# A change to a kernel

A Trainium2 kernel in raw Bass. Each change is traced through the code before it is run; then its result is given, and at the end why.

## The inputs

From the reference program:

~~~python
D_MODEL = 1024
BATCH = 1
SEQ = 256
DEPTH = 1
ATT_HEADS = 8
ATT_HEAD_DIM = 64
ATT_QK_WIDTH = ATT_HEADS * 2 * ATT_HEAD_DIM
ATT_V_WIDTH = ATT_HEADS * 2 * ATT_HEAD_DIM
BLOCK_Q = 128
SSM_WIDTH = 512
SSM_GROUP = 16
SSM_GROUPS = SSM_WIDTH // SSM_GROUP
SSM_STATE = 64
DT_MIN = 0.001
DT_MAX = 0.1
N_BRANCH = 2
IN_WIDTH = 2 * ATT_QK_WIDTH + ATT_V_WIDTH + SSM_WIDTH + N_BRANCH * D_MODEL
N_GROUPS = 4
EXPERTS_PER_GROUP = 8
N_EXPERTS = N_GROUPS * EXPERTS_PER_GROUP
EXPERT_FF = 256
TOP_K_INNER = 2
PLE_DIM = 256
EPS = 1e-6
kernel_name = 'hybrid_s5_diffattn_hiermoe_ple'
~~~

The reference program's inputs, by name, type and shape:

~~~text
x: float32 [1, 256, 1024]
p: float32 [1, 1, 256, 256]
attn_norm_g: float32 [1, 1024]
w_in: float32 [1, 1024, 5632]
b_gate: float32 [1, 2048]
q_norm_g: float32 [1, 2, 64]
k_norm_g: float32 [1, 2, 64]
lam_qk: float32 [1, 4, 64]
subln_g: float32 [1, 128]
w_attn_up: float32 [1, 1024, 1024]
ssm_lam_re: float32 [1, 32, 64]
ssm_lam_im: float32 [1, 32, 64]
ssm_log_step: float32 [1, 32]
ssm_b_re: float32 [1, 32, 64, 16]
ssm_b_im: float32 [1, 32, 64, 16]
ssm_c_re: float32 [1, 32, 16, 64]
ssm_c_im: float32 [1, 32, 16, 64]
ssm_d: float32 [1, 32, 16]
w_glu: float32 [1, 512, 512]
b_glu: float32 [1, 512]
w_ssm_up: float32 [1, 512, 1024]
w_out: float32 [1, 1024, 1024]
ffn_norm_g: float32 [1, 1024]
w_router_group: float32 [1, 1024, 4]
b_router_group: float32 [1, 4]
w_router_expert: float32 [1, 4, 1024, 8]
b_router_expert: float32 [1, 4, 8]
w_exp_gate: float32 [1, 4, 8, 1024, 256]
w_exp_up: float32 [1, 4, 8, 1024, 256]
w_exp_down: float32 [1, 4, 8, 256, 1024]
ple_norm_g: float32 [1, 1024]
w_ple_gate: float32 [1, 1024, 1024]
w_ple: float32 [1, 256, 1024]
~~~

## The kernel

This version passes the check below. Parts that the changes do not touch are left out, as marked.

~~~python
from contextlib import ExitStack
import math
import numpy as np
import concourse.bass as bass
from concourse import mybir
F32 = mybir.dt.float32
F32R = mybir.dt.float32r
I32 = mybir.dt.int32
ALU = mybir.AluOpType
ACT = mybir.ActivationFunctionType
AX = mybir.AxisListType.X
P = 128
S = 256
T = S // P
D = 1024
KC = D // P
HEADS = 8
DH = 64
SSMW = 512
SG = 32
NST = 64
SH = 16
ST = SG * NST // P
HALF = 128
LEVELS = 7
NG = 4
NE = 8
FF = 256
EPS = 1e-6
LAM_INIT = 0.8 - 0.6 * math.exp(-0.3 * 0)
SCALE = DH ** -0.5
NEG = -1e30
GELU_C = 2.0 * math.sqrt(2.0 / math.pi)
ROUND = 1.5 * 2.0 ** 23
# ... lines 35 to 37 left out
NRAW = 8
NSPL = 4
AHEAD = 3
PIECE = 2048
P_U = 0
P_QKV = 2
P_G = 14
P_GLU = P_G + 6
P_UP = 23
P_AT = 25
P_WO = 29
P_PLE = 33
N_PRE = 34
PER_BLOCK = 3 * NE
TILE_AT = {6 + j: j for j in range(ST)}
YT_AT = {k + 3: j for k, j in TILE_AT.items()}
HALF_PIECES = 2 * (P_G - P_QKV)
QN_AT = {4 * i + 4: i for i in range(4)}
QT_AT = {4 * i + 8 + h: (i, h) for i in range(4) for h in range(2)}
G_U, G_Q, G_K, G_V, G_G, G_GLU, G_UP, G_AT, G_WO, G_PLE = 0, 1, 3, 5, (7, 8, 9, 11), 10, 12, 14, 16, 18
C_BG, C_LR, C_LI, C_BGLU, C_D, C_SUB, C_QG, C_KG, C_LS = 0, 16, 32, 48, 52, 56, 57, 58, 64
def moe_order():
    order = [("g", 0, 0), ("g", 0, 1)]
    for e in range(NE):
        if e + 1 < NE:
            order += [("g", e + 1, 0), ("g", e + 1, 1)]
        order.append(("d", e, 0))
    return order
MOE = moe_order()
class Steps:
    def __init__(self, eng, sem):
        self.eng, self.sem, self.n, self.base = eng, sem, 0, 0
    def add(self, ins):
        ins.then_inc(self.sem, 1)
        self.n += 1
        return ins
    def wait(self):
        self.eng.wait_ge(self.sem, self.base + self.n)
    def do(self, ins):
        self.add(ins)
        self.wait()
def build(nc, a, out):
    ctx = ExitStack()
    with ctx:
        def sb(name, shape, dt=F32, stack=None):
            return (stack or ctx).enter_context(nc.sbuf_tensor(name, shape, dt))
        def sem(name):
            return ctx.enter_context(nc.semaphore(name))
# ... lines 86 to 117 left out
        ohc = sb("ohc", [P, T, 8])
        wl8 = sb("wl8", [P, T, NE + 1])
        wc = sb("wc", [P, NE + 1])
        cnt = sb("cnt", [P, 8])
        plan = sb("plan", [P, 2], I32)
# ... lines 123 to 167 left out
        yl = sb("yl", [P, D], F32R, stack=p3)
        pm = sb("pm", [P, T, P], F32R, stack=p3)
        pT = sb("pT", [P, S], F32R, stack=p3)
        sg = sb("sg", [P, FF], stack=p3)
# ... lines 172 to 183 left out
        def psum(name, shape):
            return ctx.enter_context(nc.psum_tensor(name, shape, F32))
        pj = psum("pj", [P, 2, 1024])
        sc = psum("sc", [P, 2, 512])
        tp = psum("tp", [P, 512])
        ov = psum("ov", [P, 512])
        xt_banks0 = [pj[:, k // 2, 512 * (k % 2):512 * (k % 2) + 512] for k in range(4)]
        xt_banks = [sc[:, 0, :], sc[:, 1, :], tp[:], ov[:]]
        raw_in = [sem(f"raw_in{i}") for i in range(NRAW)]
        hi_done = sem("hi_done")
# ... lines 194 to 254 left out
        m_ptp = sem("m_ptp")
        m_pt, m_wc = sem("m_pt"), sem("m_wc")
        m_sig, m_act = sem("m_sig"), sem("m_act")
        m_tp, m_ach, m_acl = sem("m_tp"), sem("m_ach"), sem("m_acl")
        m_yh, m_yl = sem("m_yh"), sem("m_yl")
        m_sc, m_add = sem("m_sc"), sem("m_add")
        wl_done = sem("wl_done")
# ... lines 262 to 268 left out
        def level(i, part):
            L = 2 ** i
            c, s = (pw[:, r, i, :].unsqueeze(2).to_broadcast([P, ST, L]) for r in range(2))
            return L, c, s, ptab[:, 0, :, 0:L], ptab[:, 1, :, 0:L], ptab[:, part, :, L:2 * L]
        def full(eng, G):
            eng.wait_ge(piece_used, last_piece[G] + 1)
        def read_count(G):
            return G // 2 + 2
        w_in = a["w_in"][0].rearrange("(p h c) n -> h p c n", h=2, c=4)
        def cols(w, c0):
            return [w[h, :, :, c0:c0 + 512] for h in range(2)]
# ... lines 280 to 294 left out
        pre += [half for pair in zip(cols(wo_w, 0), cols(wo_w, 512)) for half in pair] + [pl_w]
        assert len(pre) == N_PRE
        ple = cols(pg_w, 0) + cols(pg_w, 512)
        wg_e = a["w_exp_gate"][0].rearrange("n e (p h c) f -> (n e) h p (c f)", h=2, c=4)
# ... lines 299 to 304 left out
        def _(sp):
            def load(i, halves, b=0):
                if i >= NRAW:
                    sp.wait_ge(piece_used, b * PER_BLOCK + (i - NRAW + 1))
                for dst, src in halves(raw[:, i % NRAW, :]):
                    sp.dma_start(dst, src).then_inc(raw_in[i % NRAW], 16)
            def plain(src):
                k = src.shape[1]
                def halves(slot):
                    d = slot.rearrange("p (c n) -> p c n", c=k)
                    return [(d[:, 0:k // 2], src[:, 0:k // 2]), (d[:, k // 2:], src[:, k // 2:])]
                return halves
            for t in range(T):
                sp.dma_start(xin[:, t], xd[:, t]).then_inc(x_in, 16)
            for n in range(N_PRE):
                load(n, plain(pre[n]))
                if n == 0:
# ... lines 322 to 332 left out
            def block_loads(b, group):
                for i, (kind, e, h) in enumerate(MOE):
                    ex = group * NE + e
                    def halves(slot):
                        d = slot.rearrange("p (w n) -> p w n", w=2)
                        if kind == "g":
                            return [(d[:, w], m[bass.ds(ex, 1), h].rearrange("a p n -> (a p) n"))
                                    for w, m in enumerate((wg_e, wu_e))]
                        s = wd_e[bass.ds(ex, 1)].rearrange("a p (w n) -> (a p) w n", w=2)
                        return [(d[:, w], s[:, w]) for w in range(2)]
                    load(N_PRE + i, halves, b)
            with sp.Fori(0, NG) as b:
                block_loads(b, b)
            sp.wait_ge(plan_done, 1)
            nb = sp.value_load(plan[0:1, 0:1], min_val=NG, max_val=NG + 1)
            gx = sp.value_load(plan[0:1, 1:2], min_val=0, max_val=NG - 1)
            with sp.If(nb > NG):
                block_loads(NG, gx)
            for j in range(4):
                load(N_PRE + j, plain(ple[j]), nb)
            for i in range(2):
                sp.wait_ge(o_ready, i + 1)
# ... lines 355 to 357 left out
        def _(pool):
# ... lines 359 to 375 left out
            def inv_root(ap, width, dim, done):
                st.do(g.tensor_scalar(ap, ap, 1.0 / dim, EPS, ALU.mult, ALU.add))
                g.tensor_tensor(ap, ap, half_c[:, 0:width], ALU.pow).then_inc(done, 1)
            pool.wait_ge(xsq, 1)
            inv_root(nrm[:, 0:2], 2, D, xrs)
            def rload(dst, src):
                pool.dma_start(dst, src).then_inc(router_in, 16)
# ... lines 383 to 401 left out
            def rotate_back(j):
                b = j % 2
                pool.wait_ge(scan_done, j + 1)
                if j >= 2:
                    pool.wait_ge(y_pe, j - 1)
                c, s = (ptab[:, i, j, :].unsqueeze(1).to_broadcast([P, 4, HALF]) for i in range(2))
                r4 = rr[:, b, :].rearrange("p (a t) -> p a t", a=4)
                st.add(g.tensor_tensor(so[:, b, :].rearrange("p (a t) -> p a t", a=4), r4, c, ALU.mult))
                st.do(g.tensor_tensor(pp2[:].rearrange("p (a t) -> p a t", a=4), r4, s, ALU.mult))
                g.tensor_tensor(so[:, b, 0:256], so[:, b, 0:256], pp2[:, 256:512], ALU.subtract)
                g.tensor_tensor(so[:, b, 256:512], so[:, b, 256:512], pp2[:, 0:256], ALU.add).then_inc(rot_done, 1)
                pool.wait_ge(rot_done, j + 1)
# ... lines 414 to 422 left out
            for i in (1, 2):
                pool.wait_ge(xsq, i + 1)
                inv_root(nrm[:, 2 * i:2 * i + 2], 2, D, xrs)
                if i == 1:
                    zeros = mask[:, 0:P]
                    for buf, done in ((yh, m_yh), (yl, m_yl)):
                        g.tensor_copy(buf[:].rearrange("p (c n) -> p c n", c=KC),
                                      zeros.unsqueeze(1).to_broadcast([P, KC, P])).then_inc(done, 1)
                    g.tensor_copy(pT[:].rearrange("p (t n) -> p t n", t=T),
                                  zeros.unsqueeze(1).to_broadcast([P, T, P])).then_inc(m_pt, 1)
        @block.scalar
        def _(act):
            e = nc.scalar
            st = Steps(act, act_step)
            def split_hi(i, b=0):
                act.wait_ge(raw_in[i % NRAW], b * (32 * PER_BLOCK // NRAW) + 32 * (i // NRAW + 1))
                if i >= NSPL:
                    act.wait_ge(piece_used, b * PER_BLOCK + (i - NSPL + 1))
                e.activation(whi[:, i % NSPL, :], raw[:, i % NRAW, :], ACT.Copy).then_inc(hi_done, 1)
# ... lines 442 to 455 left out
            def square_sums(dst, src, k, done):
                for t in range(T):
                    ins = e.activation(dst[:, t], src[:, t], ACT.Square, accum_out=nrm[:, k + t:k + t + 1])
                ins.then_inc(done, 1)
# ... lines 460 to 462 left out
            act.wait_ge(small_pe, 1)
            e.activation(col[:], ov[:, 0:80], ACT.Copy).then_inc(col_done, 1)
            act.wait_ge(col_done, 1)
            e.activation(subg[:], col[:, C_SUB:C_SUB + 1], ACT.Copy, scale=1.0 - LAM_INIT)
# ... lines 467 to 470 left out
            def chunks_hi(filled, banks, gain):
                for k, bank in enumerate(banks):
                    act.wait_ge(filled, k + 1)
                    for q in range(2):
                        c = 2 * k + q
                        e.activation(ah[:, c, :], bank[:, q * S:q * S + S], ACT.Copy,
                                     scale=gains[:, gain, c:c + 1]).then_inc(ah_done, 1)
# ... lines 478 to 483 left out
            act.wait_ge(pt_pe, 1)
            e.activation(pth[:], tp[:].rearrange("p (c s) -> p c s", c=2), ACT.Copy).then_inc(pth_done, 1)
            def u_evac():
                full(act, G_U)
                e.activation(uT[:].rearrange("p k s -> p (k s)"), pj[:, G_U % 2, :], ACT.Copy)\
                    .then_inc(pj_read[G_U % 2], 1)
            def qk_squares(i):
                full(act, G_Q + i)
                if i:
                    act.wait_ge(pj_read[(G_Q + i - 1) % 2], read_count(G_Q + i - 1))
                else:
                    act.wait_ge(bm_done, 1)
                for q in range(16):
                    ins = e.activation(qsq[:].rearrange("p t n -> p (t n)")[:, DH * q:DH * q + DH],
                                       pj[:, (G_Q + i) % 2, DH * q:DH * q + DH], ACT.Square,
                                       accum_out=nrm[:, 16 + q:17 + q])
                ins.then_inc(ssq_done, 1)
            def qk_norm(i):
                act.wait_ge(qk_rs, i + 1)
                if i:
                    act.wait_ge(qt_pe, 2 * i)
                src, dst = pj[:, (G_Q + i) % 2, :], qn[:].rearrange("p t n -> p (t n)")
                for q in range(16):
                    ins = e.activation(dst[:, DH * q:DH * q + DH], src[:, DH * q:DH * q + DH], ACT.Copy,
                                       scale=nrm[:, 16 + q:17 + q])
                ins.then_inc(pj_read[(G_Q + i) % 2], 1)
            def qt_evac(i, half):
                act.wait_ge(qt_pe, 2 * i + half + 1)
                h0 = 4 * (i % 2) + 2 * half
                gc = C_QG if i < 2 else C_KG
                e.activation((qT if i < 2 else kT)[:, h0:h0 + 2, :].rearrange("p h s -> p (h s)"), tp[:], ACT.Copy,
                             scale=col[:, gc:gc + 1]).then_inc(qt_done, 1)
            def v_evac(i):
                G = G_V + i
                full(act, G)
                e.activation(v[:, :, 512 * i:512 * i + 512], pj[:, G % 2, :].rearrange("p (t n) -> p t n", t=2),
                             ACT.Copy).then_inc(pj_read[G % 2], 1)
            def g_evac(i):
                G = G_G[i]
                full(act, G)
                for b in range(4):
                    ins = e.activation(gT[:, 4 * i + b, :], pj[:, G % 2, b * S:b * S + S], ACT.Identity,
                                       bias=col[:, C_BG + 4 * i + b:C_BG + 4 * i + b + 1])
                ins.then_inc(pj_read[G % 2], 1)
# ... lines 528 to 531 left out
            for n in range(P_QKV, P_G):
                split_hi(n + AHEAD)
                if n == P_QKV + 1:
                    act.wait_ge(b_pe, 1)
# ... lines 536 to 546 left out
            for j in range(HEADS + 3):
                if j < HEADS + 2:
                    split_hi(P_G + j + AHEAD)
                if j >= 3:
                    act.wait_ge(ot_pe, j - 2)
                    e.activation(oh[:, j - 3, :], tp[:, 0:S], ACT.Copy, scale=subg[:, 0:1]).then_inc(oh_done, 1)
                if j in (3, HEADS):
                    act.wait_ge(z_done, 1 if j == 3 else 2)
                    e.activation(zh[:], y[:], ACT.Copy).then_inc(z_hi, 1)
                if 1 <= j <= HEADS:
                    act.wait_ge(wt_pe, j)
                    e.activation(wT[:], tp[:, 0:384], ACT.Copy).then_inc(wt_done, 1)
                if j < HEADS:
                    act.wait_ge(max_done, j + 1)
# ... lines 561 to 571 left out
                if 1 <= j <= HEADS:
                    act.wait_ge(o_full, j)
                    if j >= 2:
                        act.wait_ge(o_done, j - 1)
                    for qb in range(2):
                        ins = e.activation(osq[:, qb], ov[:, qb * P:qb * P + P], ACT.Square, accum_out=oss[:, qb:qb + 1])
                    ins.then_inc(o_sq, 1)
                if j == HEADS:
                    act.wait_ge(pj_read[G_G[3] % 2], read_count(G_G[3]))
                    e.activation(gT[:, 8:16], gT[:, 8:16], ACT.Sigmoid).then_inc(g_sig, 1)
                    e.activation(gT[:, 0:8], gT[:, 0:8], ACT.Sigmoid).then_inc(g_sig, 1)
                if j == HEADS - 1:
                    full(act, G_GLU)
                    for b in range(4):
                        ins = e.activation(f8[:, b, :], pj[:, G_GLU % 2, b * S:b * S + S], ACT.Sigmoid,
                                           bias=col[:, C_BGLU + b:C_BGLU + b + 1])
                    ins.then_inc(pj_read[G_GLU % 2], 1)
            for n in range(P_UP + 1, N_PRE):
                split_hi(n + AHEAD)
                if n in (P_AT + 2, P_WO):
                    i = 0 if n < P_WO else 1
                    act.wait_ge(mix_done, i + 1)
                    e.activation(ah[:, 4 * i:4 * i + 4, :], gT[:, 4 * i:4 * i + 4, :], ACT.Copy).then_inc(ah_done, 1)
            act.wait_ge(pj_read[0], read_count(G_WO))
            act.wait_ge(pj_read[1], read_count(G_WO + 1))
            for k in (2, 3):
                act.wait_ge(xt_pe, 4 + k + 1)
                e.activation(f8[:, 2 * k:2 * k + 2].rearrange("p c s -> p (c s)"), xt_banks[k], ACT.Copy)\
                    .then_inc(f8_done, 1)
            square_sums(xn2, x1, 2, xsq)
            e.activation(xnh[:], x1[:], ACT.Copy).then_inc(xnh_done, 1)
            act.wait_ge(ple_pe, 1)
            e.activation(pp[:, 1, :], pj[:, (G_PLE + 1) % 2, :], ACT.Copy).then_inc(pj_read[(G_PLE + 1) % 2], 1)
            act.wait_ge(lg_in, 1)
            e.activation(rt[:, :, 48:52], rt[:, :, 44:48], ACT.Exp).then_inc(lg_exp, 1)
            act.wait_ge(lg_in, 2)
            e.activation(rt[:, :, 90:91], rt[:, :, 89:90], ACT.Exp).then_inc(lg_exp, 1)
            full(act, G_PLE)
            e.activation(pp[:, 0, :], pj[:, G_PLE % 2, :], ACT.Copy).then_inc(pj_read[G_PLE % 2], 1)
            def tokens_hi():
                e.activation(hgh[:], hgf, ACT.Copy).then_inc(m_hgh, 1)
            act.wait_ge(m_hgf, 1)
            tokens_hi()
            act.wait_ge(plan_done, 1)
            nb = act.value_load(plan[0:1, 0:1], min_val=NG, max_val=NG + 1)
            with act.Fori(0, nb) as b:
                def act_hi(x):
                    act.wait_ge(m_tp, b * NE + (x + 1))
                    e.activation(ach[:, x % 2], tp[:, 0:FF].rearrange("p (r n) -> p r n", r=2), ACT.Copy).then_inc(m_ach, 1)
                for i, (kind, x, h) in enumerate(MOE):
                    if kind == "g" and h == 1 and x >= 1:
                        act_hi(x - 1)
                    split_hi(N_PRE + i + AHEAD, b)
                    if i == 4:
                        act.wait_ge(m_ptp, b + 1)
                        act.wait_ge(m_sc, (b + 1) * T)
                        e.activation(pT[:], ov[:, 0:S], ACT.Copy).then_inc(m_pt, 1)
                    if kind == "g" and h == 1:
                        act.wait_ge(piece_used, b * PER_BLOCK + (N_PRE + i + 1))
                        if x == 0:
                            act.wait_ge(m_wc, b + 1)
                        e.activation(sg[:], pj[:, 0, 512 * (x % 2):512 * (x % 2) + FF], ACT.Sigmoid,
                                     scale=wc[:, NE:NE + 1])\
                            .then_inc(m_sig, 1)
                    if kind == "d" and x == NE - 2:
                        act_hi(NE - 1)
                        act.wait_ge(m_hgf, b + 2)
                        tokens_hi()
                act.wait_ge(piece_used, b * PER_BLOCK + (N_PRE + PER_BLOCK))
                e.activation(yh[:], sc[:].rearrange("p a n -> p (a n)"), ACT.Copy).then_inc(m_yh, 1)
            act.wait_ge(router_in, 16 * 9)
            act.wait_ge(m_add, (nb + 1) * T)
            chunks_hi(xt3, xt_banks, 2)
            split_hi(N_PRE + 3, nb)
            square_sums(xn2, x1, 4, xsq)
            act.wait_ge(xrs, 3)
            for i in range(2):
                act.wait_ge(piece_used, nb * PER_BLOCK + (N_PRE + 2 * i + 2))
                for t in range(T):
                    ins = e.activation(f8[:, 4 * i + 2 * t:4 * i + 2 * t + 2].rearrange("p c s -> p (c s)"),
                                       pj[:, i, 512 * t:512 * t + 512], ACT.Sigmoid, scale=nrm[:, 4 + t:5 + t])
                ins.then_inc(pl_sig, 1)
        @block.vector
        def _(dve):
            w = nc.vector
            st = Steps(dve, dve_step)
            def split_lo(i, b=0):
                dve.wait_ge(hi_done, b * PER_BLOCK + (i + 1))
                w.tensor_tensor(wlo[:, i % NRAW, :], raw[:, i % NRAW, :], whi[:, i % NSPL, :].bitcast(F32),
                                ALU.subtract).then_inc(lo_done, 1)
            dve.wait_ge(small_in, 160)
            w.tensor_copy(smt[64:80, :].rearrange("p (g s) -> p g s", g=2),
                          lst[64:80, :].unsqueeze(2).to_broadcast([16, 2, NST])).then_inc(ls_done, 1)
            dve.wait_ge(vec_in, 32)
            lq = lamq[:].rearrange("o (a b d) -> o a b d", a=2, b=2)
            lp = lamp[:].rearrange("o (a d) -> o a d", a=2)
            st.do(w.tensor_tensor(lp, lq[:, :, 0], lq[:, :, 1], ALU.mult))
            w.reduce_sum(lams[0:1, 0:2], lp, AX).then_inc(lam_row, 1)
            dve.wait_ge(xrs, 1)
            for t in range(T):
                ins = w.tensor_scalar(xn[:, t], xin[:, t], nrm[:, t:t + 1], None, ALU.mult)
            ins.then_inc(xnd, 1)
            split_lo(0)
            dve.wait_ge(lam_exp, 1)
            st.do(w.tensor_tensor(lams[0:1, 0:1], lams[0:1, 2:3], lams[0:1, 3:4], ALU.subtract))
            w.tensor_scalar(lams[0:1, 0:1], lams[0:1, 0:1], LAM_INIT, None, ALU.add).then_inc(lam_sum, 1)
            def chunks_lo(base, banks, gain, done):
                for k, bank in enumerate(banks):
                    dve.wait_ge(ah_done, base + 2 * k + 2)
                    for q in range(2):
                        c = 2 * k + q
                        ins = w.scalar_tensor_tensor(
                            out=al[:, c, :], in0=bank[:, q * S:q * S + S], scalar=gains[:, gain, c:c + 1],
                            in1=ah[:, c, :].bitcast(F32), op0=ALU.mult, op1=ALU.subtract)
                    if k % 2:
                        ins.then_inc(done[k // 2], 1)
            chunks_lo(0, xt_banks0, 0, pj_read)
            split_lo(1)
            def V(i):
                return ss[:, i, :]
            def tt_(o, x, z, op):
                return w.tensor_tensor(o, x, z, op)
# ... lines 694 to 705 left out
            w.tensor_scalar(V(6), V(6), -1.0, math.pi / 2, ALU.mult, ALU.add).then_inc(th_done, 1)
            split_lo(2)
            st.add(tt_(V(8), lr, lr, ALU.mult))
            st.do(tt_(V(9), li, li, ALU.mult))
# ... lines 710 to 723 left out
            w.tensor_copy(ini[:, 0:1], pw[:, 1, LEVELS, 0:1]).then_inc(pow_done, 1)
            split_lo(3)
            st.add(tt_(V(10), V(3), V(7), ALU.mult))
            st.do(tt_(V(11), V(3), V(5), ALU.mult))
# ... lines 728 to 738 left out
            def spread(col_):
                return col_.unsqueeze(2).to_broadcast([P, ST, SH])
# ... lines 741 to 750 left out
            dve.wait_ge(pth_done, 1)
            tt_(ptl[:], tp[:].rearrange("p (c s) -> p c s", c=2), pth[:].bitcast(F32), ALU.subtract)\
                .then_inc(ptl_done, 1)
            for i in range(LEVELS):
# ... lines 755 to 761 left out
                if i >= 3:
                    split_lo(P_QKV + i - 1)
            dve.wait_ge(im_done, LEVELS + 1)
            dve.wait_ge(c_pe, 1)
            for r, bank in enumerate((ov, tp)):
                src = bank[:].rearrange("p (j g h) -> p j g h", j=ST, g=2)
                dst = cm[:, r].rearrange("p j (g h) -> p j g h", g=2)
# ... lines 769 to 805 left out
            def y_evac(c):
                dve.wait_ge(y_pe, 4 * c + 4)
                dve.wait_ge(pj_read[G_U % 2], read_count(G_U))
                w.scalar_tensor_tensor(out=y[:, c, :], in0=uT[:, c, :], scalar=col[:, C_D + c:C_D + c + 1],
                                       in1=ov[:, 0:S], op0=ALU.mult, op1=ALU.add).then_inc(y_read, 1)
            for k in range(5, max(YT_AT) + 1):
                if k in TILE_AT:
                    scan_tile(TILE_AT[k])
                if YT_AT.get(k, 0) % 4 == 3:
                    y_evac(YT_AT[k] // 4)
                if k % 2 == 0 and 6 <= k < HALF_PIECES:
                    split_lo(P_QKV + k // 2 + AHEAD)
            yf, tf = y[:].rearrange("p k s -> p (k s)"), tt[:].rearrange("p a n -> p (a n)")
            def gelu_argument():
                dve.wait_ge(y_read, 4)
                st.do(tt_(tf, yf, yf, ALU.mult))
                st.do(w.tensor_scalar(tf, tf, 0.044715, 1.0, ALU.mult, ALU.add))
                tt_(tf, tf, yf, ALU.mult).then_inc(gelu_in, 1)
            def gelu_product():
                dve.wait_ge(gelu_sig, 1)
                tt_(yf, yf, tf, ALU.mult).then_inc(z_done, 1)
            for j in range(HEADS + 3):
                if j >= 3:
                    dve.wait_ge(oh_done, j - 2)
                    w.scalar_tensor_tensor(out=ol[:, j - 3, :], in0=tp[:, 0:S], scalar=subg[:, 0:1],
                                           in1=oh[:, j - 3, :].bitcast(F32), op0=ALU.mult, op1=ALU.subtract)\
                        .then_inc(ol_done, 1)
# ... lines 833 to 847 left out
                if j < HEADS + 2:
                    split_lo(P_G + j + AHEAD)
                if j < HEADS:
                    dve.wait_ge(e_done, j + 1)
# ... lines 852 to 865 left out
                if 1 <= j <= HEADS:
# ... lines 867 to 869 left out
                    for qb in range(2):
                        ins = w.tensor_scalar(on[:, qb, :], ov[:, qb * P:qb * P + P], oss[:, qb:qb + 1], None, ALU.mult)
                    ins.then_inc(o_done, 1)
                if j == 1:
# ... lines 874 to 877 left out
            def pair(i, G):
                full(dve, G)
                return pj[:, G % 2, :].rearrange("p (c s) -> p c s", c=4)
            for n in range(P_UP + 1, N_PRE):
                if n == P_PLE:
                    dve.wait_ge(xres_in, 16)
                    for i in range(2):
                        G = G_WO + i
# ... lines 886 to 889 left out
                    for k in range(2):
                        dve.wait_ge(xt_pe, 4 + k + 1)
                        w.tensor_copy(f8[:, 2 * k:2 * k + 2].rearrange("p c s -> p (c s)"), xt_banks[k])\
                            .then_inc(f8_done, 1)
                split_lo(n + AHEAD)
                if n in (P_UP + 1, P_UP + 2):
                    i = n - P_UP - 1
# ... lines 897 to 916 left out
            def R(k0, k1):
                return rt[:, :, k0:k1]
            def wide(k, n):
                return rt[:, :, k:k + 1].to_broadcast([P, T, n])
            logits = ov[:, 0:128].rearrange("p (t n) -> p t n", t=T)[:, :, 0:36]
            for t in range(T):
                st.add(w.scalar_tensor_tensor(out=rt[:, t, 0:36], in0=logits[:, t, :], scalar=nrm[:, 2 + t:3 + t],
# ... lines 924 to 927 left out
            def first_max(vals, k_max, n, dst):
                st.do(tt_(dst, vals, wide(k_max, n), ALU.is_equal))
                st.do(tt_(dst, dst, desc[:, 0:n].unsqueeze(1).to_broadcast([P, T, n]), ALU.mult))
                st.do(w.reduce_max(R(37, 38), dst, AX))
                return tt_(dst, dst, wide(37, n), ALU.is_equal)
# ... lines 933 to 937 left out
            dve.wait_ge(rank_pe, 1)
            ranks = ov[:, 128:136].rearrange("p (t n) -> p t n", t=T)
            st.do(tt_(R(40, 44), ranks, R(56, 60), ALU.mult))
            st.add(w.tensor_scalar(cnt[:, 0:4], ov[:, 136:140], float(P), None, ALU.is_gt))
            st.do(w.reduce_sum(R(95, 96), R(40, 44), AX))
            st.add(w.tensor_copy(slotc[:, :, 0:NG], wide(95, NG)))
# ... lines 944 to 951 left out
            def one_hot(b):
                for t in range(T):
                    ins = w.tensor_scalar(pm[:, t, :], iota[:], slotc[:, t, bass.ds(b, 1)], ohc[:, t, bass.ds(b, 1)],
                                          ALU.is_equal, ALU.mult)
                ins.then_inc(m_pm, 1)
            def tokens_scaled():
                tt_(hgf, pj[:, 1, :].rearrange("p (c s) -> p c s", c=KC),
                    gains[:, 1, :].unsqueeze(2).to_broadcast([P, KC, P]), ALU.mult).then_inc(m_hgf, 1)
            def tokens_lo():
                tt_(hgl[:], hgf, hgh[:].bitcast(F32), ALU.subtract).then_inc(m_hgl, 1)
            one_hot(0)
            le = R(4, 36).rearrange("p t (n e) -> p t n e", n=NG)
            prod = R(96, 128).rearrange("p t (n e) -> p t n e", n=NG)
            st.do(tt_(prod, le, R(56, 60).unsqueeze(3).to_broadcast([P, T, NG, NE]), ALU.mult))
            st.do(w.reduce_sum(R(60, 68), prod.rearrange("p t n e -> p t e n"), AX))
            st.do(w.reduce_max(R(68, 69), R(60, 68), AX))
            st.do(first_max(R(60, 68), 68, NE, R(72, 80)))
            st.do(w.scalar_tensor_tensor(out=R(60, 68), in0=R(72, 80), scalar=NEG, in1=R(60, 68),
                                         op0=ALU.mult, op1=ALU.add))
            st.do(w.reduce_max(R(69, 70), R(60, 68), AX))
            st.do(first_max(R(60, 68), 69, NE, R(80, 88)))
            tt_(R(89, 90), R(69, 70), R(68, 69), ALU.subtract).then_inc(lg_in, 1)
            dve.wait_ge(lg_exp, 2)
            st.do(w.reduce_sum(R(52, 53), R(48, 52), AX))
            st.add(w.reciprocal(R(53, 54), R(52, 53)))
            st.do(w.tensor_scalar(R(91, 92), R(90, 91), 1.0, None, ALU.add))
            st.do(w.reciprocal(R(92, 93), R(91, 92)))
            st.do(tt_(R(93, 94), R(92, 93), R(53, 54), ALU.mult))
            for t in range(T):
                r = nrm[:, 2 + t:3 + t]
                st.add(w.tensor_scalar(rt[:, t, 93:94], rt[:, t, 93:94], r, r, ALU.mult, ALU.mult))
            st.add(w.tensor_copy(wl8[:, :, NE:NE + 1], nrm[:, 2:4].unsqueeze(2)))
            st.wait()
            st.do(tt_(R(94, 95), R(93, 94), R(90, 91), ALU.mult))
            for t in range(T):
                st.add(w.tensor_scalar(wl8[:, t, 0:NE], rt[:, t, 72:80], rt[:, t, 93:94], None, ALU.mult))
            st.wait()
            for t in range(T):
                ins = w.scalar_tensor_tensor(out=wl8[:, t, 0:NE], in0=rt[:, t, 80:88], scalar=rt[:, t, 94:95],
                                             in1=wl8[:, t, 0:NE], op0=ALU.mult, op1=ALU.add)
            ins.then_inc(wl_done, 1)
            dve.wait_ge(m_gat, 1)
            tokens_scaled()
            dve.wait_ge(m_hgh, 1)
            tokens_lo()
            nb = dve.value_load(plan[0:1, 0:1], min_val=NG, max_val=NG + 1)
            with dve.Fori(0, nb) as b:
                def act_lo(x):
                    dve.wait_ge(m_ach, b * NE + (x + 1))
                    tt_(acl[:, x % 2], tp[:, 0:FF].rearrange("p (r n) -> p r n", r=2), ach[:, x % 2].bitcast(F32), ALU.subtract)\
                        .then_inc(m_acl, 1)
                def tokens_added(t, base, pair=1):
                    dve.wait_ge(m_sc, base + (t + 1))
                    tt_(x1[:, t, :], x1[:, t, :], pj[:, pair, :], ALU.add).then_inc(m_add, 1)
                for i, (kind, x, h) in enumerate(MOE):
                    if kind == "g" and h == 1 and x >= 1:
                        act_lo(x - 1)
                    if i in (2, 4):
                        tokens_added(i // 2 - 1, b * T)
                    split_lo(N_PRE + i + AHEAD, b)
                    if i == 0:
                        dve.wait_ge(m_ptp, b + 1)
                        w.tensor_copy(wc[:], tp[:, 400:400 + NE + 1]).then_inc(m_wc, 1)
                    if i == 12:
                        one_hot(b + 1)
                    if i == 18:
                        dve.wait_ge(m_gat, b + 2)
                        tokens_scaled()
                    if kind == "g" and h == 1:
                        if x == 0:
                            dve.wait_ge(m_wc, b + 1)
                        gu = pj[:, 0, 512 * (x % 2):512 * (x % 2) + 512]
                        dve.wait_ge(m_sig, b * NE + (x + 1))
                        w.scalar_tensor_tensor(out=a1[:], in0=gu[:, 0:FF], scalar=wc[:, x:x + 1], in1=sg[:],
                                               op0=ALU.mult, op1=ALU.mult).then_inc(moe_step, 1)
                        dve.wait_ge(moe_step, b * NE + (x + 1))
                        tt_(ac[:, x % 2, :], a1[:], gu[:, FF:2 * FF], ALU.mult).then_inc(m_act, 1)
                    if kind == "d" and x == NE - 2:
                        act_lo(NE - 1)
                        dve.wait_ge(m_hgh, b + 2)
                        tokens_lo()
                dve.wait_ge(m_yh, b + 2)
                tt_(yl[:], sc[:].rearrange("p a n -> p (a n)"), yh[:].bitcast(F32), ALU.subtract).then_inc(m_yl, 1)
            for t in range(T):
                tokens_added(t, nb * T, t)
            chunks_lo(10, xt_banks, 2, [al_done, al_done])
            split_lo(N_PRE + 3, nb)
            for i in range(2):
                dve.wait_ge(pl_sig, i + 1)
                sgm = f8[:, 4 * i:4 * i + 4].rearrange("p c s -> p (c s)").rearrange("p (t n) -> p t n", t=T)
                st.do(tt_(sgm, sgm, pp[:, :, 512 * i:512 * i + 512], ALU.mult))
                xs = x1[:, :, 512 * i:512 * i + 512]
                tt_(xs, xs, sgm, ALU.add).then_inc(o_ready, 1)
        @block.tensor
        def _(pe):
            m = nc.tensor
            def mm3(o, lh, ll, rh, rl, start, stop):
                m.matmul(o, lh, rh, start=start, stop=False, skip_group_check=True)
                m.matmul(o, lh, rl, start=False, stop=False, skip_group_check=True)
                return m.matmul(o, ll, rh, start=False, stop=stop, skip_group_check=True)
            def split(i):
                return [t.rearrange("p (c n) -> p c n", c=4) for t in parts(i)]
            def parts(i):
                return whi[:, i % NSPL, :], wlo[:, i % NRAW, :]
            def ready(i, b=0):
                pe.wait_ge(lo_done, b * PER_BLOCK + (i + 1))
            def pair_free(G):
                pe.wait_ge(pj_read[G % 2], read_count(G) - 1)
            def by_width(i, G, rhs, part, blocks, last):
                wh, wl = split(i)
                for blk in blocks:
                    o = pj[:, G % 2, blk * S:blk * S + S]
                    for c in range(4):
                        cg = 4 * part[0] + c
                        ins = mm3(o, wh[:, c, blk * P:blk * P + P], wl[:, c, blk * P:blk * P + P],
                                  rhs[0][:, cg, :], rhs[1][:, cg, :],
                                  start=(part[0] == 0 and c == 0 and blk % 2 == 0),
                                  stop=(part[0] == part[1] - 1 and c == 3))
                if last:
                    ins.then_inc(piece_used, 1)
                return ins
            def by_token(o, i, t, part, b=0):
                wh, wl = split(i)
                for c in range(4):
                    cg = 4 * part[0] + c
                    ins = mm3(o, ah[:, cg, t * P:t * P + P], al[:, cg, t * P:t * P + P], wh[:, c, :], wl[:, c, :],
                                start=(part[0] == 0 and c == 0), stop=(part[0] == part[1] - 1 and c == 3))
                return ins
            pe.wait_ge(consts, 8)
            pe.wait_ge(small_in, 160)
            pe.wait_ge(ls_done, 1)
            m.transpose(ov[:, 0:80], smt[:], ident[0:80, 0:80]).then_inc(small_pe, 1)
            def transposes(src, banks, done):
                for k, bank in enumerate(banks):
                    for q in range(2):
                        for t in range(T):
                            ins = m.transpose(bank[:, q * S + t * P:q * S + t * P + P], src[:, t, 2 * k + q::KC],
                                              ident[:])
                    ins.then_inc(done, 1)
# ... lines 1091 to 1093 left out
            for c in range(2):
                for t in range(T):
                    ins = m.transpose(tp[:, c * S + t * P:c * S + t * P + P], pst[:, t, c::2], ident[:])
            ins.then_inc(pt_pe, 1)
            for h in range(2):
# ... lines 1099 to 1103 left out
            def b_and_c_transposed():
# ... lines 1105 to 1111 left out
                pe.wait_ge(ptl_done, 1)
                for r, bank in enumerate((ov, tp)):
                    for k in range(4):
                        ins = m.transpose(bank[:, k * P:k * P + P], cst[:, r, k, :], ident[:])
                ins.then_inc(c_pe, 1)
            def lambda_spread():
                pe.wait_ge(lam_sum, 1)
                pe.wait_ge(bT_done, 2)
                m.matmul(sc[:, 1, 0:1], ones[0:1, :], lams[0:1, 0:1], start=True, stop=True).then_inc(lam_pe, 1)
            def state_inputs(j):
                b, q, k = j % 2, 32 * (j % 4), j // 4
                if j == 0:
                    pe.wait_ge(pj_read[G_U % 2], read_count(G_U))
                if j == 1:
                    pe.wait_ge(lam_done, 1)
                if j >= 2:
                    pe.wait_ge(bu_read, j - 1)
                for r in range(2):
                    ins = m.matmul(sc[:, b, r * S:r * S + S], bT[q:q + 32, r, k, :], uT[q:q + 32, k, :],
                                   start=True, stop=True)
                ins.then_inc(bu_full, 1)
            def state_outputs(j):
                b, q, k = j % 2, 32 * (j % 4), j // 4
                if j == 0:
                    pe.wait_ge(cm_done, 1)
                elif j % 4 == 0:
                    pe.wait_ge(y_read, k)
                pe.wait_ge(rot_done, j + 1)
                for r in range(2):
                    ins = m.matmul(ov[q:q + 32, 0:S], cm[:, r, j, :], so[:, b, r * S:r * S + S],
                                   start=(r == 0), stop=(r == 1), skip_group_check=True)
                ins.then_inc(y_pe, 1)
            def qk_transposes(i, half):
                pe.wait_ge(pj_read[(G_Q + i) % 2], read_count(G_Q + i))
                if 2 * i + half:
                    pe.wait_ge(qt_done, 2 * i + half)
                for q in range(2):
                    for t in range(T):
                        hd = (2 * half + q) * P
                        ins = m.transpose(tp[:, q * S + t * P:q * S + t * P + P], qn[:, t, hd:hd + P], ident[:])
                ins.then_inc(qt_pe, 1)
            for n in range(P_QKV, P_G):
                G = G_Q + (n - P_QKV) // 2
# ... lines 1155 to 1174 left out
            def scores(h):
                if h == 0:
                    pe.wait_ge(qt_done, 8)
                    pe.wait_ge(bu_read, ST)
                else:
                    pe.wait_ge(max_done, h)
                for mp in range(2):
                    r = slice(DH * mp, DH * mp + DH)
                    m.matmul(sc[:, mp, 0:P], qT[r, h, 0:P], kT[r, h, 0:P], start=True, stop=True)
                    ins = m.matmul(sc[:, mp, P:3 * P], qT[r, h, P:S], kT[r, h, :], start=True, stop=True)
                ins.then_inc(s_full, 1)
            def weights_transposed(h):
                pe.wait_ge(w_done, h + 1)
                if h >= 2:
                    pe.wait_ge(ol_done, h - 1)
                for q in range(3):
                    ins = m.transpose(tp[:, q * P:q * P + P], ww[:, q * P:q * P + P], ident[:])
                ins.then_inc(wt_pe, 1)
            def values(h):
                pe.wait_ge(wt_done, h + 1)
                if h == 0:
                    pe.wait_ge(y_read, 4)
                    pe.wait_ge(pj_read[G_V % 2], read_count(G_V))
                    pe.wait_ge(pj_read[(G_V + 1) % 2], read_count(G_V + 1))
                else:
                    pe.wait_ge(o_done, h)
                e = slice(P * h, P * h + P)
                m.matmul(ov[:, 0:P], wT[:, 0:P], v[:, 0, e], start=True, stop=True)
                m.matmul(ov[:, P:2 * P], wT[:, P:2 * P], v[:, 0, e], start=True, stop=False)
                m.matmul(ov[:, P:2 * P], wT[:, 2 * P:3 * P], v[:, 1, e], start=False, stop=True).then_inc(o_full, 1)
            def outputs_transposed(h):
                pe.wait_ge(o_done, h + 1)
                if h == HEADS - 1:
                    pe.wait_ge(ol_done, h)
                for t in range(T):
                    ins = m.transpose(tp[:, t * P:t * P + P], on[:, t, :], ident[:])
                ins.then_inc(ot_pe, 1)
            for j in range(HEADS + 2):
# ... lines 1213 to 1238 left out
            for n in range(P_AT, P_WO):
                G = G_AT + (n - P_AT) // 2
# ... lines 1241 to 1254 left out
                pe.wait_ge(pj_read[i], read_count(G_WO))
            transposes(x1, xt_banks, xt_pe)
            def embedding(t):
                wh, wl_ = (part.rearrange("p (c n) -> p c n", c=2) for part in parts(P_PLE))
                for q in range(2):
                    for c in range(2):
                        ins = mm3(pj[:, (G_PLE + t) % 2, 512 * q:512 * q + 512],
                                  pth[:, c, t * P:t * P + P], ptl[:, c, t * P:t * P + P],
                                  wh[:, c, 512 * q:512 * q + 512], wl_[:, c, 512 * q:512 * q + 512],
                                  start=(c == 0), stop=(c == 1))
                return ins
            ready(P_PLE)
            embedding(1).then_inc(ple_pe, 1)
            pe.wait_ge(f8_done, 4)
            pe.wait_ge(wr_done, 1)
            for t in range(T):
                for c in range(KC):
                    ins = m.matmul(ov[:, 64 * t:64 * t + 36], f8[:, c, t * P:t * P + P], wr[:, c, :],
                                   start=(c == 0), stop=(c == KC - 1))
            ins.then_inc(lg_pe, 1)
            embedding(0).then_inc(piece_used, 1)
            pe.wait_ge(grp_done, 1)
            g0, g1 = rt[:, 0, 56:60], rt[:, 1, 56:60]
            m.matmul(ov[:, 128:132], upper[:], g0, start=True, stop=True)
            m.matmul(ov[:, 132:136], ones[:], g0, start=True, stop=False)
            m.matmul(ov[:, 132:136], upper[:], g1, start=False, stop=True)
            m.matmul(ov[:, 136:140], ones[:], g0, start=True, stop=False)
            m.matmul(ov[:, 136:140], ones[:], g1, start=False, stop=True).then_inc(rank_pe, 1)
            def gather():
                for c in range(KC):
                    o = pj[:, 1, c * P:c * P + P]
                    for t in range(T):
                        m.matmul(o, xnh[:, t, c::KC], pm[:, t, :], start=(t == 0), stop=False)
                        ins = m.matmul(o, xnl[:, t, c::KC], pm[:, t, :], start=False, stop=(t == T - 1))
                ins.then_inc(m_gat, 1)
            pe.wait_ge(xnh_done, 1)
            pe.wait_ge(xnl_done, 1)
            pe.wait_ge(m_pm, 1)
            pe.wait_ge(pj_read[(G_PLE + 1) % 2], read_count(G_PLE + 1))
            gather()
            pe.wait_ge(wl_done, 1)
            pe.wait_ge(pj_read[G_PLE % 2], read_count(G_PLE))
            pe.wait_ge(plan_done, 1)
            nb = pe.value_load(plan[0:1, 0:1], min_val=NG, max_val=NG + 1)
            def scatter(t, pair=1):
                for q in range(2):
                    o = pj[:, pair, 512 * q:512 * q + 512]
                    m.matmul(o, pT[:, t * P:t * P + P], yh[:, 512 * q:512 * q + 512], start=True, stop=False)
                    ins = m.matmul(o, pT[:, t * P:t * P + P], yl[:, 512 * q:512 * q + 512],
                                   start=False, stop=True)
                ins.then_inc(m_sc, 1)
            pe.wait_ge(m_yh, 1)
            with pe.Fori(0, nb) as b:
                pe.wait_ge(m_pt, b + 1)
                for t in range(T):
                    m.transpose(ov[:, t * P:t * P + P], pm[:, t, :].bitcast(F32), ident[:])
                for t in range(T):
                    ins = m.matmul(tp[:, 400:400 + NE + 1], pm[:, t, :].bitcast(F32), wl8[:, t, :],
                                   start=(t == 0), stop=(t == T - 1))
                ins.then_inc(m_ptp, 1)
                def act_transposes(x):
                    pe.wait_ge(m_act, b * NE + (x + 1))
                    if x == 0:
                        pe.wait_ge(m_wc, b + 1)
                    for r in range(2):
                        ins = m.transpose(tp[:, r * P:r * P + P], ac[:, x % 2, r::2], ident[:])
                    ins.then_inc(m_tp, 1)
                for i, (kind, x, h) in enumerate(MOE):
                    ready(N_PRE + i, b)
                    if kind == "g":
                        if i == 0:
                            pe.wait_ge(m_hgl, b + 1)
                        wh, wl_ = (t.rearrange("p (w c n) -> p w c n", w=2, c=4) for t in parts(N_PRE + i))
                        o = pj[:, 0, 512 * (x % 2):512 * (x % 2) + 512].rearrange("p (w n) -> p w n", w=2)
                        for c in range(4):
                            ins = mm3(o, hgh[:, 4 * h + c, :], hgl[:, 4 * h + c, :], wh[:, :, c, :], wl_[:, :, c, :],
                                      start=(h == 0 and c == 0), stop=(h == 1 and c == 3))
                        ins.then_inc(piece_used, 1)
                        if h == 0 and x >= 1:
                            act_transposes(x - 1)
                    else:
                        wh, wl_ = (t.rearrange("p (c n) -> p c n", c=2) for t in parts(N_PRE + i))
                        pe.wait_ge(m_acl, b * NE + (x + 1))
                        for q in range(2):
                            for c in range(2):
                                ins = mm3(sc[:, q, :], ach[:, x % 2, c, :], acl[:, x % 2, c, :],
                                          wh[:, c, 512 * q:512 * q + 512], wl_[:, c, 512 * q:512 * q + 512],
                                          start=(x == 0 and c == 0), stop=(x == NE - 1 and c == 1))
                            if q == 0 and x == NE - 2:
                                act_transposes(NE - 1)
                        ins.then_inc(piece_used, 1)
                    if i == 1:
                        pe.wait_ge(m_yl, b + 1)
                        pe.wait_ge(m_hgf, b + 1)
                        scatter(0)
                    if i == 3:
                        pe.wait_ge(m_add, b * T + 1)
                        scatter(1)
                    if i == 14:
                        pe.wait_ge(m_pm, b + 2)
                        pe.wait_ge(m_add, (b + 1) * T)
                        gather()
            pe.wait_ge(m_yl, nb + 1)
            pe.wait_ge(m_pt, nb + 1)
            pe.wait_ge(m_hgf, nb + 1)
            for t in range(T):
                scatter(t, t)
            pe.wait_ge(m_add, (nb + 1) * T)
            transposes(x1, xt_banks, xt3)
            for j in range(4):
                ready(N_PRE + j, nb)
                if j < 2:
                    pe.wait_ge(al_done, 3 + j)
                for t in range(T):
                    ins = by_token(pj[:, j // 2, 512 * t:512 * t + 512], N_PRE + j, t, (j % 2, 2))
                ins.then_inc(piece_used, 1)
_INS = ['x', 'p', 'attn_norm_g', 'w_in', 'b_gate', 'q_norm_g', 'k_norm_g', 'lam_qk', 'subln_g', 'w_attn_up',
        'ssm_lam_re', 'ssm_lam_im', 'ssm_log_step', 'ssm_b_re', 'ssm_b_im', 'ssm_c_re', 'ssm_c_im', 'ssm_d',
        'w_glu', 'b_glu', 'w_ssm_up', 'w_out', 'ffn_norm_g', 'w_router_group', 'b_router_group',
        'w_router_expert', 'b_router_expert', 'w_exp_gate', 'w_exp_up', 'w_exp_down',
        'ple_norm_g', 'w_ple_gate', 'w_ple']
def kernel(**inputs):
    import numpy as _np
    import concourse.bacc as _bacc
    from concourse import mybir as _mybir
    from concourse.bass_utils import run_bass_kernel_spmd as _run
    nc = _bacc.Bacc("TRN2", target_bir_lowering=False, num_devices=1)
    arrays, args = {}, {}
    for name in _INS:
        arr = _np.ascontiguousarray(inputs[name])
        arrays[f"in_{name}_dram"] = arr
        args[name] = nc.dram_tensor(f"in_{name}_dram", arr.shape, _mybir.dt.from_np(arr.dtype),
                                    kind="ExternalInput").ap()
    out = nc.dram_tensor("out_0_dram", (1, S, D), _mybir.dt.float32, kind="ExternalOutput").ap()
    build(nc, args, out)
    r = _run(nc, [arrays], core_ids=[0])
    return r.results[0]["out_0_dram"]
~~~

## The check

Each version is built for the chip and then run in the instruction-level simulator with its race detector on. The run must end, and the outputs must be finite and agree with the reference within bounds. A version can fail by a data race, a semaphore race, a deadlock, NaN or inf, wrong values, a read of memory that it has not written, or a refusal by the build. The simulator fills memory that was never written with NaN and refuses most reads of bytes that still belong to an earlier tile.

## Change 1, to the kernel above

~~~diff
--- before.py
+++ after.py
@@ -621,6 +621,8 @@
                 for i, (kind, x, h) in enumerate(MOE):
                     if kind == "g" and h == 1 and x >= 1:
                         act_hi(x - 1)
+                    if kind == "d" and x == NE - 1:
+                        act_hi(x)
                     split_hi(N_PRE + i + AHEAD, b)
                     if i == 4:
                         act.wait_ge(m_ptp, b + 1)
@@ -634,7 +636,6 @@
                                      scale=wc[:, NE:NE + 1])\
                             .then_inc(m_sig, 1)
                     if kind == "d" and x == NE - 2:
-                        act_hi(NE - 1)
                         act.wait_ge(m_hgf, b + 2)
                         tokens_hi()
                 act.wait_ge(piece_used, b * PER_BLOCK + (N_PRE + PER_BLOCK))
@@ -1006,9 +1007,13 @@
                 for i, (kind, x, h) in enumerate(MOE):
                     if kind == "g" and h == 1 and x >= 1:
                         act_lo(x - 1)
+                    if kind == "d" and x == NE - 1:
+                        act_lo(x)
                     if i in (2, 4):
                         tokens_added(i // 2 - 1, b * T)
-                    split_lo(N_PRE + i + AHEAD, b)
+                    last = kind == "g" and h == 1 and x == NE - 1
+                    if not last:
+                        split_lo(N_PRE + i + AHEAD, b)
                     if i == 0:
                         dve.wait_ge(m_ptp, b + 1)
                         w.tensor_copy(wc[:], tp[:, 400:400 + NE + 1]).then_inc(m_wc, 1)
@@ -1026,8 +1031,9 @@
                                                op0=ALU.mult, op1=ALU.mult).then_inc(moe_step, 1)
                         dve.wait_ge(moe_step, b * NE + (x + 1))
                         tt_(ac[:, x % 2, :], a1[:], gu[:, FF:2 * FF], ALU.mult).then_inc(m_act, 1)
+                    if last:
+                        split_lo(N_PRE + i + AHEAD, b)
                     if kind == "d" and x == NE - 2:
-                        act_lo(NE - 1)
                         dve.wait_ge(m_hgh, b + 2)
                         tokens_lo()
                 dve.wait_ge(m_yh, b + 2)
@@ -1303,15 +1309,17 @@
                     ins = m.matmul(o, pT[:, t * P:t * P + P], yl[:, 512 * q:512 * q + 512],
                                    start=False, stop=True)
                 ins.then_inc(m_sc, 1)
-            pe.wait_ge(m_yh, 1)
-            with pe.Fori(0, nb) as b:
-                pe.wait_ge(m_pt, b + 1)
+            def slots_to_tokens():
                 for t in range(T):
                     m.transpose(ov[:, t * P:t * P + P], pm[:, t, :].bitcast(F32), ident[:])
                 for t in range(T):
                     ins = m.matmul(tp[:, 400:400 + NE + 1], pm[:, t, :].bitcast(F32), wl8[:, t, :],
                                    start=(t == 0), stop=(t == T - 1))
                 ins.then_inc(m_ptp, 1)
+            slots_to_tokens()
+            pe.wait_ge(m_yh, 1)
+            pe.wait_ge(m_pt, 1)
+            with pe.Fori(0, nb) as b:
                 def act_transposes(x):
                     pe.wait_ge(m_act, b * NE + (x + 1))
                     if x == 0:
@@ -1334,14 +1342,16 @@
                             act_transposes(x - 1)
                     else:
                         wh, wl_ = (t.rearrange("p (c n) -> p c n", c=2) for t in parts(N_PRE + i))
+                        if x == NE - 1:
+                            act_transposes(x)
+                            pe.wait_ge(m_pt, b + 2)
+                            slots_to_tokens()
                         pe.wait_ge(m_acl, b * NE + (x + 1))
                         for q in range(2):
                             for c in range(2):
                                 ins = mm3(sc[:, q, :], ach[:, x % 2, c, :], acl[:, x % 2, c, :],
                                           wh[:, c, 512 * q:512 * q + 512], wl_[:, c, 512 * q:512 * q + 512],
                                           start=(x == 0 and c == 0), stop=(x == NE - 1 and c == 1))
-                            if q == 0 and x == NE - 2:
-                                act_transposes(NE - 1)
                         ins.then_inc(piece_used, 1)
                     if i == 1:
                         pe.wait_ge(m_yl, b + 1)
~~~

### Trace

1. The hunks, in order.
   - ACT: `act_hi(NE - 1)` leaves the `x == NE - 2` down piece and becomes `act_hi(x)` at the head of the `x == NE - 1` down piece. It reads `tp[:, 0:256]`, writes `ach`, and uses `m_tp` and `m_ach`.
   - DVE: `act_lo` makes the same move (`tp`, `acl`, `m_acl`). At the last h == 1 gate piece, `split_lo` moves behind the `m_act` increment (`wlo`, `lo_done`).
   - PE: the transposes into `ov` and the products into `tp[:, 400:409]` become `slots_to_tokens()`. It is called once before the loop and once per trip inside the last down piece (`pm`, `wl8`, `m_ptp`, `m_pt`).
   - PE: `act_transposes(7)` moves from between the halves of d6 to the head of d7.

2. MOE positions are g00 0, g01 1, g10 2, g11 3, d0 4, ..., d3 13, g50 14, ..., g60 17, g61 18, d5 19, g70 20, g71 21, d6 22, d7 23. So `last` is i = 21, and the moved calls stand at i = 23.

3. Counts of `m_ptp`. The call before the loop gives 1 and trip b gives b+2. DVE at i = 0 waits for `b + 1`, and ACT at i = 4 waits for `b + 1`. Trip 0 is met by the first call, trip 1 by trip 0's call, and the last call (nb+1) has no waiter. The threshold also names the right block: the call in trip b reads `pm` of block b+1, and trip b+1 consumes it. The counts agree.

4. Is `pm` the right block at i = 23? DVE writes `one_hot(b + 1)` at i = 12, and PE waits `pe.wait_ge(m_pm, b + 2)` at i = 14 before `gather()`. The next write, at i = 12 of trip b+1, follows DVE's wait on `m_ptp >= b+2` at i = 0. That increment rides the last matmul of `slots_to_tokens`, and the tensor page states that matmuls complete in program order. On the last trip the column is nb, which `gather()` already used. Both directions are ordered.

5. Is the first call safe without `m_pt`? It writes `ov` and `tp` and does not touch `pT`. Earlier readers of `ov` are the logits and ranks on DVE, whose `st` waits precede `wl_done`, which PE awaits. The `f8` copies out of `tp` and `ov` are covered by `pe.wait_ge(f8_done, 4)`. `pm` is covered by `m_pm >= 1`, and `wl8` by `wl_done`. `pe.wait_ge(m_pt, 1)` still precedes the scatters that read `pT`.

6. `ov` inside the loop. ACT reads `ov[:, 0:S]` at i = 4 and raises `m_pt`. Pool gave the first increment, so trip b brings it to b+2. PE waits `pe.wait_ge(m_pt, b + 2)` before rewriting `ov` at i = 23. That wait orders the bank `ov`.

7. Does the new order of waits lock up?
   - PE at d6 needs `m_acl` = 8b+7. DVE gives it in `act_lo(6)` at the head of i = 21, after ACT's `act_hi(6)` at the head of its i = 21, fed by `act_transposes(6)` at PE i = 20.
   - PE at d7 needs `ready` for piece 23, split at DVE i = 20, and `m_act` = 8b+8, raised at DVE i = 21 before the deferred `split_lo`.
   - ACT at i = 22 needs piece_used through 21 for its split, and `m_hgf` = b+2 from DVE i = 18, after the gather at PE i = 14.
   - ACT at i = 23 needs `m_tp` = 8b+8 from PE's d7. DVE needs `m_ach`, and PE then needs `m_acl`.

   No cycle closes.

8. Was the old `act_hi(NE - 1)` guarding `hgh`? `tokens_hi()` at i = 22 overwrites `hgh`, which g71 reads. ACT at i = 21 already waits `piece_used >= b * PER_BLOCK + N_PRE + 22`, which rides the last matmul of g71. `tokens_lo` follows `m_hgh`, so `hgl` is behind that wait too.

9. `wc` is rewritten at i = 0 of trip b+1. Its last ACT reader is the sigmoid of x = 7, and DVE waited for that `m_sig`. DVE's reads of `wc` in trip b end with the first product of x = 7, awaited through `moe_step`. This is settled.

10. `tp` before `act_transposes(7)`. The previous readers are `act_hi(6)` and `act_lo(6)`, and d6 waited for `m_acl` = 8b+7. The write of `tp[:, 0:256]` is safe.

11. `tp` after it. The PE stream at d7 is:
    - `act_transposes(x)`, with `ins.then_inc(m_tp, 1)`, value 8b+8;
    - `pe.wait_ge(m_pt, b + 2)`;
    - `slots_to_tokens()`, which contains `m.matmul(tp[:, 400:400 + NE + 1], ...)`;
    - only then `pe.wait_ge(m_acl, b * NE + (x + 1))`.

    Once `m_tp` reaches 8b+8, ACT reads `tp[:, 0:FF]` in `act_hi(7)`. Then DVE reads `tp[:, 0:FF]` in `act_lo(7)`. What holds the PE product into `tp` until these reads are over?

12. `m_pt` = b+2 was raised at ACT's i = 4, long before, so that wait passes at once. `m_act` and `ready` of piece 23 are also earlier than the reads. No wait between the `m_tp` increment and the `tp` product depends on `m_ach` or `m_acl` of x = 7. The two `ov` transposes in between only take time; they do not wait for ACT or DVE.

13. Are the accesses in one bank? `tp = psum("tp", [P, 512])` is 512 fp32, or 2048 bytes per partition, exactly one bank. Columns 0..255 are bytes 0..1023, and columns 400..408 are bytes 1600..1635. All 128 partitions are used, hence all four quadrants. The bytes are disjoint, but the Trainium skill's PSUM page says that a TensorE write and a ScalarE or VectorE read on the same bank and quadrant collide even at disjoint columns. It says the hardware raises an error instead of arbitrating, so semaphores must guard by bank.

14. The earlier code kept this rule for this pair. There, `tp[:, 400:409]` was written at the loop head, after d7's `m_acl` wait of the previous trip. DVE's copy to `wc` was protected from `act_transposes(0)` by `pe.wait_ge(m_wc, b + 1)`, although those bytes are disjoint too. In the new code that second guard remains, while the first is lost because the call precedes the `m_acl` wait.

15. Trip 0 by hand. `m_tp` reaches 8 and ACT starts its 256-column read. PE meanwhile runs two transposes into `ov` and goes on to two 9-column products into `tp`, while ACT reads and DVE's subtraction follows. Every trip repeats it, and no semaphore orders either reader with the product.

16. Remaining places. After d7 PE writes `tp` next in `act_transposes(0)` of trip b+1, behind `m_wc`. The final transposes into `xt_banks` wait for `m_add`, and PE's own order covers its earlier writes. The deferred `split_lo` keeps the order of `lo_done`. Shapes and operands are unchanged.

17. Weighing: values, counts and progress come out right. The fault is the unordered `tp` bank access at d7, present on every trip: PE writes columns 400..408 while ACT and then DVE read columns 0..255. The forecast is a PSUM bank conflict reported as a data race. The remaining doubt is whether the detector judges by bank or only by bytes.

Verdict before the run: it fails with a data race (chance of passing: 10 in 100).

### Result

The version failed with a data race.

~~~text
PsumBankConflict: PSUM bank conflict (core 0): Activation READ(tp) and the earlier PE WRITE(tp) both use PSUM bank 6, partitions 0-31, and nothing orders them: the earlier instruction is PE instruction #1863 and engine Activation is only synchronized with PE instructions through #1859.
Prior Instruction I-4938 :  PE Matmult out=[dt.float32@tp_set+400:[[512, 128], [1, 9]]] in=[dt.float32@wl8_set+9:[[18, 128], [1, 9]], dt.float32@pm_set+128:[[256, 128], [1, 128]]] start_tensor_calc=False stop_tensor_calc=True tile_size=(128, 128) tile_position=(0, 0)  update:S[m_ptp]++1
Current Instruction I-1512 : ACT Activation wait:S[m_tp]>=R[Activation_tmp_1509] out=[dt.float32r@ach_set+256:[[512, 128], [1, 256]]] in=[dt.float32@tp_set:[[512, 128], [1, 256]], 0, 1, 0] func=ActivationFunctionType.Copy  update:S[m_ach]++1
~~~

## Trying a fix

Steps 11 to 15 found this fault: PE #1863 is the `tp` product at column 400 that raises `m_ptp`, while Activation I-1512, the `ach_set+256` copy of `act_hi(7)`, is ordered through PE #1859 only, by its `m_tp` wait. Both use bank 6.

~~~diff
--- before.py
+++ after.py
@@ -1344,7 +1344,7 @@
                         wh, wl_ = (t.rearrange("p (c n) -> p c n", c=2) for t in parts(N_PRE + i))
                         if x == NE - 1:
-                            act_transposes(x)
                             pe.wait_ge(m_pt, b + 2)
                             slots_to_tokens()
+                            act_transposes(x)
                         pe.wait_ge(m_acl, b * NE + (x + 1))
                         for q in range(2):
~~~

The product now follows d6's wait for `m_acl` = 8b+7, so the earlier `tp` readers are done, and precedes `m_tp` = 8b+8, so ACT and then DVE read after it. DVE's `wc` copy still follows `act_lo(7)` in program order. `m_pt` = b+2 comes from ACT's i = 4, so the earlier wait adds no cycle, and no count changes. The remaining risk is a second fault from the other moves, hidden so far. Chance of passing: 91 in 100.

The patched version passed the check.

The run confirms that PE's product and the reads of `tp` are now ordered, in the simulator; the patched version was not run on a chip. It cures the fault with no added wait, and keeps both the call before the loop and the move of `act_transposes(7)` to d7. It gives up the overlap of `slots_to_tokens()` with `act_hi(7)` and `act_lo(7)`.

## Why change 1 failed

The deciding rule, that a TensorE write and a ScalarE or VectorE read may not use one bank and quadrant at the same time, even at disjoint columns, comes from the Trainium skill's PSUM page, and the checker applies it. Before the change the product stood at the loop head, behind the previous trip's `m_acl` wait in d7. On a chip, accesses that overlap would raise `PSUM_COLLISION` and can spoil the read; how often is not run.

The trace in hindsight. The forecast before the first run was right. Steps 11 to 13 decided it, and they hold. Step 17's doubt, whether the detector judges by bank, is settled: it reports the conflict for disjoint columns. The DVE read in `act_lo(7)` is not named by the message; the code leaves it unordered in the same way, and the patched version orders it too.

To carry over. When one engine's access to PSUM is moved ahead of a wait on another engine's accesses, check every column of that bank in the same quadrants, since a wait that guarded disjoint columns there may be the only thing that kept the engines apart.
